# A change to a kernel

A Trainium2 kernel in raw Bass. Each change is traced through the code before it is run; then its result is given, and at the end why.

## The inputs

From the reference program:

~~~python
D_MODEL = 1024
BATCH = 1
SEQ = 256
DEPTH = 2
N_A_LAYERS = DEPTH // 2
N_B_LAYERS = DEPTH - N_A_LAYERS
CONV_WIDTH = 3
D_FF = ((8 * D_MODEL // 3 + 127) // 128) * 128
HEAD_DIM = 128
N_HEADS = D_MODEL // HEAD_DIM
BLOCK_SIZE = 256
TOP_K_BLOCKS = 3
Q_CHUNK = 128
EPS = 1e-6
kernel_name = "yoco_shortconv_moba_convffn"
_drawn_inputs = setup_inputs
def setup_inputs(seed: int = 0) -> dict:
    key = jax.random.key(seed)
    ks = jax.random.split(key, 16)
    D, F = D_MODEL, D_FF
    def nrm(k, shape, fan_in):
        return jax.random.normal(k, shape, jnp.float32) * (fan_in ** -0.5)
    def gain(k, shape):
        return 1.0 + 0.05 * jax.random.normal(k, shape, jnp.float32)
    return {
        "x": jax.random.normal(ks[0], (BATCH, SEQ, D), jnp.float32),
        "norm_mix": gain(ks[1], (DEPTH, D)),
        "norm_ffn": gain(ks[2], (DEPTH, D)),
        "ffn_w_up": nrm(ks[3], (DEPTH, D, 2 * F), D),
        "ffn_conv": nrm(ks[4], (DEPTH, CONV_WIDTH, F), CONV_WIDTH),
        "ffn_conv_b": 0.01 * jax.random.normal(ks[5], (DEPTH, F), jnp.float32),
        "ffn_w_down": nrm(ks[6], (DEPTH, F, D), F),
        "a_w_in": nrm(ks[7], (N_A_LAYERS, D, 3 * D), D),
        "a_conv": nrm(ks[8], (N_A_LAYERS, CONV_WIDTH, D), CONV_WIDTH),
        "a_w_out": nrm(ks[9], (N_A_LAYERS, D, D), D),
        "kv_norm": gain(ks[10], (D,)),
        "w_kv": nrm(ks[11], (D, 2 * D), D),
        "b_w_q": nrm(ks[12], (N_B_LAYERS, D, D), D),
        "b_w_o": nrm(ks[13], (N_B_LAYERS, D, D), D),
        "final_norm": gain(ks[14], (D,)),
    }
def setup_inputs(seed=0):
    import zlib
    import numpy as np
    out = dict(_drawn_inputs(seed))
    spreads = {}
    factors = {'ffn_conv_b': 8.0, 'kv_norm': 3.929}
    for name, (base, spread) in spreads.items():
        noise = np.random.default_rng([zlib.crc32(name.encode()), seed]).standard_normal(out[name].shape)
        drawn = base * np.exp(spread * noise) if base else spread * noise
        out[name] = __import__('jax').numpy.asarray(drawn.astype(out[name].dtype))
    for name, factor in factors.items():
        out[name] = (out[name] * factor).astype(out[name].dtype)
    return out
~~~

## The kernel

This version passes the check below. Parts that the changes do not touch are left out, as marked.

~~~python
from contextlib import ExitStack
import concourse.bass as bass
from concourse import mybir
F32 = mybir.dt.float32
F32R = mybir.dt.float32r
ALU = mybir.AluOpType
ACT = mybir.ActivationFunctionType
AX_X = mybir.AxisListType.X
P = 128
EPS = 1e-6
RAW = 6
SPLIT = 3
MASKED = -1e30
def build(nc, x, norm_mix, norm_ffn, ffn_w_up, ffn_conv, ffn_conv_b, ffn_w_down,
          a_w_in, a_conv, a_w_out, kv_norm, w_kv, b_w_q, b_w_o, final_norm, out):
    _, S, D = x.shape
    F = ffn_conv.shape[2]
    KD = D // P
    NH = D // P
    TAPS = ffn_conv.shape[1]
    UNITS = F // (2 * P)
    FT = F // P
    COLS = KD * 256
    SCALE = float(P) ** -0.5
    SLOPE = [2.0 ** (-8.0 * (h + 1) / NH) for h in range(NH)]
    assert S == 2 * P and D == 1024 and UNITS * 2 * P == F and COLS == 2 * D and UNITS % 4 == 3
    A_IN, A_B, A_OUT = 0, KD, KD + KD // 2
    FFN = [A_OUT + KD // 2, 0]
# ... lines 29 to 37 left out
    AHEAD = [FFN[0] + 1, V0 + 1, FFN[1] + 1]
# ... lines 39 to 73 left out
    out_rows = out[0].rearrange("(t p) n -> p t n", p=P)
    with ExitStack() as ctx:
        def sb(name, shape, dt=F32):
            return ctx.enter_context(nc.sbuf_tensor(name, shape, dt))
        def sem(name):
            return ctx.enter_context(nc.semaphore(name))
        raw = sb("raw", [P, RAW, COLS])
        wgt = sb("wgt", [P, 2, SPLIT + 1, COLS], F32R)
        xs = sb("xs", [P, 2, D])
        hA = sb("hA", [P, 2, KD, S], F32R)
        mix_hi = sb("mix_hi", [P, KD, S], F32R)
        mix_lo = sb("mix_lo", [P, KD, S], F32R)
        v_hi = sb("v_hi", [P, 2, D], F32R)
        v_lo = sb("v_lo", [P, 2, D], F32R)
        kq_hi = sb("kq_hi", [P, 2, 2, 512], F32R)
        kq_lo = sb("kq_lo", [P, 2, 2, 512], F32R)
        pt_hi = sb("pt_hi", [P, 2, 384], F32R)
        pt_lo = sb("pt_lo", [P, 2, 384], F32R)
        scratch = sb("scratch", [P, 2 * D])
        gain = sb("gain", [P, D])
        dist = sb("dist", [P, 384])
        ident = sb("ident", [P, P])
        par_rows = sb("par_rows", [P, 3, P])
        a_par = sb("a_par", [P, (TAPS + 1) * KD])
        g_par = sb("g_par", [P, KD])
        inv_ms = sb("inv_ms", [P, 2])
        f_par = sb("f_par", [P, 2, (TAPS + 1) * FT + KD])
        sumsq = sb("sumsq", [P, 2, 2])
        msq = sb("msq", [P, 2, 2])
        tail_sq = sb("tail_sq", [P, 1])
# ... lines 104 to 109 stand in the diff
        rinv = sb("rinv", [P, 2, 2])
        hB = wgt[:, :, SPARE, :].rearrange("p a (k n) -> p a k n", k=KD)
        normed = scratch[:].rearrange("p (t n) -> p t n", t=2)
        inv_all = dist[:, 0:S]
        x_scaled = scratch[:].rearrange("p (h t k n) -> p h t k n", h=2, t=2, k=4)
        conv_out = scratch[:].rearrange("p (f n) -> p f n", f=KD)
        glu = scratch[:, 0:1024].rearrange("p (b e n) -> p b e n", b=2, e=2)
        logits = scratch[:, 0:768].rearrange("p (e n) -> p e n", e=2)
        opening = scratch[:, 1024:2048].rearrange("p (t n) -> p t n", t=2)
        whole = scratch[:, 1024:2048].rearrange("p (b e n) -> p b e n", b=2, e=2)
        a_whole = gain[:].rearrange("p (b e n) -> p b e n", b=2, e=2)
        act_hi = kq_hi[:].rearrange("p a b n -> p (a b n)").rearrange("p (u e n) -> p u e n", u=4, e=2)
        act_lo = kq_lo[:].rearrange("p a b n -> p (a b n)").rearrange("p (u e n) -> p u e n", u=4, e=2)
        pair = [ctx.enter_context(nc.psum_tensor(f"pair{i}", [P, 2, 512], F32)) for i in range(2)]
        acc = [[ctx.enter_context(nc.psum_tensor(f"acc{t}{h}", [P, 512], F32)) for h in range(2)] for t in range(2)]
        by_rows = [pair[t][:, 0, :] for t in range(2)]
        tr = [pair[h][:, 1, :] for h in range(2)]
        main = [pair[b][:, :, 0:256] for b in range(2)]
        cross = [pair[b][:, :, 256:512] for b in range(2)]
# ... lines 129 to 131 left out
        gained = sem("gained")
# ... lines 133 to 135 left out
        zeroed = sem("zeroed")
# ... lines 137 to 140 left out
        slot_done = sem("slot_done")
# ... lines 142 to 153 left out
        ms_part = sem("ms_part")
        ms_full = sem("ms_full")
        rstd_ready = sem("rstd_ready")
# ... lines 157 to 180 left out
        f_sum = sem("f_sum")
# ... lines 182 to 197 left out
        exp_ready = sem("exp_ready")
        rinv_ready = sem("rinv_ready")
        probs_ready = sem("probs_ready")
        probs_T = sem("probs_T")
        pt_hi_ready = sem("pt_hi_ready")
        pt_lo_ready = sem("pt_lo_ready")
        heads_out = sem("heads_out")
        stored = sem("stored")
        tail_done = sem("tail_done")
        tail_x = sem("tail_x")
# ... lines 208 to 213 stand in the diff
        STAT = [0, 1, 2, 2, 3, 4]
        GAIN = [norm_mix[0], norm_ffn[0], kv_norm, norm_mix[1], norm_ffn[1], final_norm]
        HID = [hA, hA, hA, hB, hA]
        LAST = [A_OUT + KD // 2 - 1, FFN[0] + 3 * UNITS - 1, O0 + KD // 2 - 1, FFN[1] + 3 * UNITS - 1]
        GAINED = [1, 4, 5]
        def turned(n, t, h):
            return step4(n if n < 3 else n - 1, t, h)
        def by_feature(t, h):
            return normed[:, t, 512 * h:512 * h + 512].rearrange("p (k n) -> p k n", k=4)
        def step4(n, t, h):
            return 4 * n + 2 * t + h + 1
        def start_step(t, h):
            return 2 * h + t + 1
        BY_HALF = [(t, h) for h in range(2) for t in range(2)]
        def a_turn(i, b):
            return 2 * i + b + 1
        def f_turn(l, j, b):
# ... lines 231 to 236 stand in the diff
            def load(s, src, turn=None):
                if s >= RAW:
                    sp.wait_ge(w_lo_ready, after(s - RAW + 1, turn, TURN))
                if s == RAW:
                    sp.wait_ge(early_lo, 1)
                sp.dma_start(raw[:, s % RAW, :].rearrange("p (k n) -> p k n", k=src.shape[1]), src).then_inc(landed[s % RAW], 16)
            def wide(w, c0):
                return w[:, :, bass.ds(c0, 256)]
            def ffn_loads(l, j, turn=None):
                s, at = gate_slot(l, j), after(j, turn, LOOPED)
# ... lines 247 to 250 left out
            def ffn_stream(l):
                for j in range(3):
                    ffn_loads(l, j)
                with sp.Fori(0, TURNS) as turn:
                    for j in range(3, 3 + LOOPED):
                        ffn_loads(l, j, turn)
                for i in range(2):
                    j = UNITS - 2 + i
                    load(FFN[l] + 3 * UNITS - 2 + i, down_rows[l][:, 2 * j:2 * j + 2, :])
            def x_block(t, h):
                sp.dma_start(xs[:, t, 512 * h:512 * h + 512], x_rows[:, t, 512 * h:512 * h + 512]).then_inc(x_in[t][h], 16)
            def first_quarter(q):
                part = raw[:, 0, :].rearrange("p (q k n) -> p q k n", q=4, n=256)[:, q]
                sp.dma_start(part, in_rows[:, 2 * q:2 * q + 2, D:D + 256]).then_inc(first_landed[q] if q < 3 else landed[0], 16)
# ... lines 265 to 273 left out
            for g, landing in enumerate((second_landed, landed[1])):
                sp.dma_start(halves[:, g], in_rows[:, 4 * g:4 * g + 4, 2 * D:2 * D + 256]).then_inc(landing, 16)
                if g == 0:
                    sp.dma_start(par_rows[KD:(TAPS + 1) * KD, 0, :],
                                 a_conv[0].rearrange("t (k n) -> (t k) n", n=P)).then_inc(par_in, 16)
                    for l in range(2):
                        sp.dma_start(par_rows[0:TAPS * FT, 1 + l, :],
                                     ffn_conv[l].rearrange("t (k n) -> (t k) n", n=P)).then_inc(par_in, 16)
                        sp.dma_start(par_rows[TAPS * FT:(TAPS + 1) * FT, 1 + l, :],
                                     ffn_conv_b[l].rearrange("(k n) -> k n", n=P)).then_inc(par_in, 16)
                    for l, weight in enumerate((kv_norm, norm_mix[1])):
                        sp.dma_start(par_rows[(TAPS + 1) * FT:(TAPS + 1) * FT + KD, 1 + l, :],
                                     weight.rearrange("(k n) -> k n", n=P)).then_inc(par_in, 16)
            load(2, wide(in_rows, D + 256))
            load(3, wide(in_rows, 2 * D + 256))
            for i in range(2, KD // 2):
                load(A_IN + 2 * i, wide(in_rows, D + 256 * i))
                load(A_IN + 2 * i + 1, wide(in_rows, 2 * D + 256 * i))
# ... lines 292 to 294 left out
                load(A_OUT + i, aout_rows[:, 2 * i:2 * i + 2, :])
            ffn_stream(0)
            for i in range(KD // 2):
                load(V0 + i, wide(kv_rows, D + 256 * (0, 1, 3, 2)[i]))
            for i in range(KD // 2):
                load(KQ0 + 2 * i, wide(kv_rows, 256 * i))
                load(KQ0 + 2 * i + 1, wide(q_rows, 256 * i))
            for i in range(KD // 2):
                load(O0 + i, o_rows[:, 2 * i:2 * i + 2, :])
            ffn_stream(1)
            for h in range(2):
# ... lines 306 to 315 stand in the diff
                pool.wait_ge(ms_full, 2 * z + t + 1)
# ... lines 317 to 323 stand in the diff
            early = [w[:, 0:COLS // 4] for w in split_slot(0)]
            pool.tensor_tensor(early[1], raw[:, 0, 0:COLS // 4], early[0].bitcast(F32), ALU.subtract).then_inc(early_lo, 1)
            for t in range(2):
                root(0, t)
            pool.wait_ge(inv_all_ready, 1)
            for i in range(KD // 2):
                pool.wait_ge(a_sum, a_turn(i, 0))
                c = a_whole[:, 0]
                pool.tensor_tensor(c, c, inv_all.unsqueeze(1).to_broadcast([P, 2, S]), ALU.mult).then_inc(c_scaled, 1)
            pool.wait_ge(c_scaled, KD // 2)
            pool.iota(dist[:, 0:128], pattern=[[1, 128]], base=0, channel_multiplier=-1,
# ... lines 335 to 348 stand in the diff
                act.wait_ge(landed[s % RAW], after(16 * (s // RAW + 1), turn, 16 * (TURN // RAW)))
                if s >= SPLIT:
                    act.wait_ge(slot_done, after(before(s) + 1, turn, TURN))
                act.activation(split_slot(s)[0], raw[:, s % RAW, :], ACT.Copy).then_inc(w_hi_ready, 2 if s + 1 in AHEAD else 1)
            def hi_ahead(o):
                s = AHEAD[o]
                act.wait_ge(landed[s % RAW], 16 * (s // RAW + 1))
                if o == 2:
                    act.wait_ge(slot_done, O0)
                act.activation(split_slot(s)[0], raw[:, s % RAW, :], ACT.Copy).then_inc(ahead_hi, 1)
            def square(z, t, h):
                part = xs[:, t, 512 * h:512 * h + 512]
                if z:
                    act.wait_ge(x_new, step4(z - 1, t, h))
                    spare = acc[t][h][:]
                else:
# ... lines 365 to 367 left out
                    spare = gain[:, 0:512]
                act.activation(spare, part, ACT.Square, accum_out=sumsq[:, t, h:h + 1]).then_inc(squared, 1)
            def start_hi(t, h):
                act.wait_ge(normed_ready, start_step(t, h))
                act.activation(hA[:, 0, 4 * h:4 * h + 4, P * t:P * t + P], x_scaled[:, h, t],
                               ACT.Copy).then_inc(h_hi_ready, 1)
            def h_hi(n, t, h):
                if n == 2:
                    act.wait_ge(kv_scaled, 2 * t + h + 1)
                elif n == 3:
                    act.wait_ge(normed_ready, step4(3, t, h))
# ... lines 379 to 381 left out
                act.activation(HID[n][:, 0, 4 * h:4 * h + 4, P * t:P * t + P], part, ACT.Copy).then_inc(h_hi_ready, 1)
            def load_gain(n):
                if n > 1:
                    act.wait_ge(normed_ready, step4(GAINED[GAINED.index(n) - 1], 1, 1))
                else:
                    act.wait_ge(gated, KD // 2)
                act.dma_start(gain[:], GAIN[n].rearrange("(a n) -> a n", a=1).to_broadcast([P, D])).then_inc(gain_in, 16)
# ... lines 389 to 402 left out
            def shared_boundary():
# ... lines 404 to 410 left out
                act.wait_ge(rstd_ready, 6)
                act.wait_ge(x_new, step4(1, 1, 1))
                act.activation(normed[:, 1, 512:], xs[:, 1, 512:], ACT.Copy, scale=rstd[:, 1:2]).then_inc(late_normed, 1)
                for h in range(2):
                    h_hi(2, 1, h)
            def copy_opening(s, t, o, r):
                if t:
                    act.wait_ge(slot_done, s + 2)
                else:
                    act.wait_ge(rows_done, r)
                act.activation(opening[:, t, :], by_rows[t], ACT.Copy).then_inc(opening_copied, 1)
            def tap_zero(l, j, gate, turn=None):
                g = glu[:, j % 2]
                for e in range(2):
                    f = after(2 * j + e, turn, 2 * LOOPED)
                    ins = act.activation(g[:, e, :], gate[:, e, :], ACT.Identity,
                                         bias=f_par[:, l, bass.ds(f + TAPS * FT, 1)],
                                         scale=f_par[:, l, bass.ds(f + (TAPS - 1) * FT, 1)])
# ... lines 429 to 433 left out
            def acts(U, j, turn=None):
                act.wait_ge(act_full, after(U + 1, turn, LOOPED))
                act.activation(act_hi[:, j % 4], glu[:, j % 2], ACT.Copy).then_inc(act_hi_ready, 1)
            def unit(l, j, turn=None):
# ... lines 438 to 440 left out
                act.wait_ge(slot_done, after(s + 1, turn, TURN))
                if U:
                    act.wait_ge(conv_op, after(4 * U, turn, 4 * LOOPED))
                act.activation(whole[:, 0], cross[0], ACT.Copy).then_inc(f_cross, 1)
                hi(s + 3, turn)
                act.wait_ge(f_sum, after(f_turn(l, j, 0), turn, 2 * LOOPED))
                tap_zero(l, j, whole[:, 0], turn)
                silu(U, j, turn)
                act.wait_ge(slot_done, after(s + 2, turn, TURN))
                act.wait_ge(act_full, after(U, turn, LOOPED))
                act.activation(whole[:, 1], cross[1], ACT.Copy).then_inc(f_cross, 1)
# ... lines 452 to 471 left out
            def exp(h):
                e = h % 2
                act.wait_ge(nbias_ready, h + 1)
                for t, cols in ((0, slice(0, 128)), (1, slice(128, 384))):
                    act.activation(logits[:, e, cols], logits[:, e, cols], ACT.Exp, bias=nbias[:, e, t:t + 1],
                                   scale=SCALE, accum_out=psums[:, e, t:t + 1]).then_inc(exp_ready, 1)
            def kq_copy(i):
                act.wait_ge(slot_done, KQ0 + i + 1)
                if i >= 2:
                    act.wait_ge(kq_lo_ready, i - 1)
                else:
                    act.wait_ge(h_lo_ready, step4(3, 1, i))
                act.activation(whole[:, i % 2], cross[i % 2], ACT.Copy).then_inc(kq_cross, 1)
            def kq(i):
                act.wait_ge(kq_sum, i + 1)
                act.activation(kq_hi[:, i // 2 % 2, i % 2, :].rearrange("p (e n) -> p e n", e=2), whole[:, i % 2],
                               ACT.Copy).then_inc(kq_hi_ready, 1)
            def v(q, t):
                if t:
                    act.wait_ge(slot_done, V0 + 2 * q + 2)
                else:
                    act.wait_ge(rows_done, 2 + q)
                act.activation(v_hi[:, t, 512 * q:512 * q + 512], by_rows[t], ACT.Copy).then_inc(v_hi_ready, 1)
            def first_quarter_hi(q):
                act.wait_ge(*((first_landed[q], 16) if q < 3 else (landed[0], 16)))
                part = slice(q * COLS // 4, (q + 1) * COLS // 4)
                act.activation(split_slot(0)[0][:, part], raw[:, 0, part],
                               ACT.Copy).then_inc(first_hi if q < 3 else w_hi_ready, 1)
            def second_half_hi(g):
                act.wait_ge(*((landed[1], 16) if g else (second_landed, 16)))
                part = slice(g * COLS // 2, (g + 1) * COLS // 2)
                act.activation(split_slot(1)[0][:, part], raw[:, 1, part],
                               ACT.Copy).then_inc(w_hi_ready if g else second_hi, 1)
# ... lines 505 to 519 left out
            def mixer_cross(i, b):
                if i < KD // 2:
                    act.wait_ge(slot_done, A_IN + 2 * i + b + 1)
# ... lines 523 to 526 left out
                else:
                    act.wait_ge(slot_done, A_B + 2 * (i - KD // 2) + b + 1)
                    k = 2 * (i - KD // 2) + b
                    act.wait_ge(*((gated, k - 1) if k >= 2 else (a_conv_done, KD) if k else (cx_ready, KD // 2)))
                act.activation(a_whole[:, b], cross[b], ACT.Copy).then_inc(a_cross, 1)
# ... lines 532 to 534 left out
            act.activation(inv_all, acc[0][0][:, 0:S], ACT.Copy).then_inc(inv_all_ready, 1)
# ... lines 536 to 543 left out
            def mixed(i):
                act.wait_ge(gated, i + 1)
                act.activation(mix_hi[:, 2 * i:2 * i + 2, :], conv_out[:, 2 * i:2 * i + 2, :],
                               ACT.Copy).then_inc(mix_hi_ready, 1)
# ... lines 548 to 578 left out
            def heads_probs(p):
                for e in range(2):
                    act.wait_ge(probs_T, 2 * p + e + 1)
                    act.activation(pt_hi[:, e, :], head_bank(2 * p + e)[:, 0:384], ACT.Copy).then_inc(pt_hi_ready, 1)
            def heads_mixed(p):
                for e in range(2):
                    act.wait_ge(heads_out, 2 * p + e + 1)
                    act.activation(mix_hi[:, 2 * p + e, :], head_bank(2 * p + e)[:, 0:256], ACT.Copy).then_inc(mix_hi_ready, 1)
# ... lines 587 to 604 left out
            heads_mixed(NH // 2 - 1)
            hi(FFN[1])
            boundary(2, 4)
            ffn(1)
            def last_boundary():
                def scale_first(h):
                    cols = slice(512 * h, 512 * h + 512)
                    act.wait_ge(gained, step4(GAINED.index(5), 0, h))
                    act.activation(normed[:, 0, cols], normed[:, 0, cols], ACT.Copy, scale=rstd[:, 0:1]).then_inc(normed_ready, 1)
                for h in range(2):
                    square(4, 0, h)
                act.wait_ge(rstd_ready, 9)
# ... lines 617 to 631 stand in the diff
            def lo(s, turn=None):
                dve.wait_ge(w_hi_ready, after(s + 1, turn, TURN))
                whi, wlo = split_slot(s)
                dve.tensor_tensor(wlo, raw[:, s % RAW, :], whi.bitcast(F32),
                                  ALU.subtract).then_inc(w_lo_ready, 2 if s + 1 in AHEAD else 1)
            def lo_half(s, g):
                dve.wait_ge(w_hi_ready, s + 1)
                whi, wlo = [w[:, g * COLS // 2:(g + 1) * COLS // 2] for w in split_slot(s)]
                ins = dve.tensor_tensor(wlo, raw[:, s % RAW, g * COLS // 2:(g + 1) * COLS // 2], whi.bitcast(F32), ALU.subtract)
                if g:
                    ins.then_inc(w_lo_ready, 1)
            def lo_ahead(o):
                dve.wait_ge(ahead_hi, o + 1)
                whi, wlo = split_slot(AHEAD[o])
                dve.tensor_tensor(wlo, raw[:, AHEAD[o] % RAW, :], whi.bitcast(F32), ALU.subtract).then_inc(ahead_lo, 1)
            def residual(r, t, h):
                dve.wait_ge(*((slot_done, LAST[r] + 1) if t and h else (acc_done, 3 * r + 2 * t + h + 1)))
                part = xs[:, t, 512 * h:512 * h + 512]
                if r:
                    dve.tensor_tensor(part, part, acc[t][h][:], ALU.add).then_inc(x_new, 1)
                else:
                    dve.wait_ge(rstd_ready, t + 1)
                    dve.scalar_tensor_tensor(out=part, in0=acc[t][h][:], scalar=rstd[:, t:t + 1], in1=part,
                                             op0=ALU.mult, op1=ALU.add).then_inc(x_new, 1)
            def mean_square(z, t):
                dve.wait_ge(squared, step4(z, t, 0) if z else start_step(t, 0))
                dve.tensor_scalar(msq[:, t, 0:1], sumsq[:, t, 0:1], 1.0 / D, EPS, ALU.mult, ALU.add).then_inc(ms_part, 1)
                dve.wait_ge(squared, step4(z, t, 1) if z else start_step(t, 1))
                dve.wait_ge(ms_part, 2 * z + t + 1)
                dve.tensor_scalar(msq[:, t, 1:2], sumsq[:, t, 1:2], 1.0 / D, msq[:, t, 0:1],
                                  ALU.mult, ALU.add).then_inc(ms_full, 1)
            def apply_gain(n, t, h):
                dve.wait_ge(gain_in, 16 * (GAINED.index(n) + 1))
                dve.wait_ge(x_new, step4(STAT[n] - 1, t, h))
                cols = slice(512 * h, 512 * h + 512)
                dve.tensor_tensor(normed[:, t, cols], xs[:, t, cols], gain[:, cols], ALU.mult).then_inc(gained, 1)
            def normalise(n, t):
                dve.wait_ge(rstd_ready, 2 * STAT[n] + t + 1)
                for h in range(2):
                    cols = slice(512 * h, 512 * h + 512)
                    if n == 2:
                        dve.wait_ge(x_new, step4(1, t, h))
                        dve.tensor_scalar(normed[:, t, cols], xs[:, t, cols], rstd[:, t:t + 1], None,
                                          ALU.mult).then_inc(normed_ready, 1)
                    else:
                        dve.wait_ge(gained, step4(GAINED.index(n), t, h))
                        dve.tensor_scalar(normed[:, t, cols], normed[:, t, cols], rstd[:, t:t + 1], None,
                                          ALU.mult).then_inc(normed_ready, 1)
            def feature_scale(n, t):
                for h in range(2):
                    dve.wait_ge(x_T, step4(2, t, h))
                    if n == 3:
                        dve.wait_ge(h_lo_ready, step4(2, t, h))
                    at = (TAPS + 1) * FT + 4 * h
                    weights = f_par[:, n - 2, at:at + 4].unsqueeze(2).to_broadcast([P, 4, P])
                    dve.tensor_tensor(by_feature(t, h), acc[t][h][:].rearrange("p (k n) -> p k n", k=4), weights,
                                      ALU.mult).then_inc(kv_scaled if n == 2 else normed_ready, 1)
            def h_lo(n, t):
                for h in range(2):
                    dve.wait_ge(h_hi_ready, step4(n, t, h))
# ... lines 692 to 695 left out
            def shared_boundary():
# ... lines 697 to 705 left out
                dve.wait_ge(rstd_ready, 6)
                dve.tensor_scalar(normed[:, 1, 0:512], xs[:, 1, 0:512], rstd[:, 1:2], None, ALU.mult).then_inc(normed_ready, 2)
# ... lines 708 to 727 left out
            def taps(l, j, gate, turn=None):
                U, g = l * UNITS + j, glu[:, j % 2]
                dve.wait_ge(tap0, after(U + 1, turn, LOOPED))
                for back in (1, 2):
                    for e in range(2):
# ... lines 733 to 735 left out
                        dst = g[:, e, back:S]
                        dve.scalar_tensor_tensor(out=dst, in0=gate[:, e, 0:S - back],
                                                 scalar=f_par[:, l, bass.ds(f + (TAPS - 1 - back) * FT, 1)],
                                                 in1=dst, op0=ALU.mult, op1=ALU.add).then_inc(conv_op, 1)
            def glued(l, j, up, turn=None):
                U, g = l * UNITS + j, glu[:, j % 2]
                dve.wait_ge(silu_done, after(U + 1, turn, LOOPED))
                dve.tensor_tensor(g, g, up, ALU.mult).then_inc(act_full, 1)
# ... lines 744 to 748 left out
            def unit(l, j, turn=None):
# ... lines 750 to 752 left out
                dve.wait_ge(f_cross, after(f_turn(l, j, 0), turn, 2 * LOOPED))
                dve.tensor_tensor(whole[:, 0], whole[:, 0], main[0], ALU.add).then_inc(f_sum, 1)
                lo(s + 3, turn)
                taps(l, j, whole[:, 0], turn)
                dve.wait_ge(f_cross, after(f_turn(l, j, 1), turn, 2 * LOOPED))
                dve.tensor_tensor(whole[:, 1], whole[:, 1], main[1], ALU.add).then_inc(f_sum, 1)
                dve.wait_ge(f_sum, after(f_turn(l, j, 1), turn, 2 * LOOPED))
# ... lines 760 to 779 left out
            def a_whole_sum(i, b):
                dve.wait_ge(a_cross, a_turn(i, b))
                dve.tensor_tensor(a_whole[:, b], a_whole[:, b], main[b], ALU.add).then_inc(a_sum, 1)
            c_all, cx = a_whole[:, 0], a_whole[:, 1]
            def conv_a(i):
                dve.wait_ge(a_sum, a_turn(i, 1))
                dve.wait_ge(c_scaled, i + 1)
                dve.tensor_tensor(cx, c_all, cx, ALU.mult).then_inc(cx_ready, 1)
                dve.wait_ge(cx_ready, i + 1)
                for e in range(2):
                    f = 2 * i + e
                    tap = [a_par[:, (c + 1) * KD + f:(c + 1) * KD + f + 1] for c in range(TAPS)]
                    dve.tensor_scalar(conv_out[:, f, :], cx[:, e, :], tap[2], None, ALU.mult).then_inc(a_conv_op, 1)
                    dve.wait_ge(a_conv_op, 2 * f + 1)
                    dve.scalar_tensor_tensor(out=conv_out[:, f, 1:S], in0=cx[:, e, 0:S - 1], scalar=tap[1],
                                             in1=conv_out[:, f, 1:S], op0=ALU.mult, op1=ALU.add).then_inc(a_conv_op, 1)
                    dve.wait_ge(a_conv_op, 2 * f + 2)
                    dve.scalar_tensor_tensor(out=conv_out[:, f, 2:S], in0=cx[:, e, 0:S - 2], scalar=tap[0],
                                             in1=conv_out[:, f, 2:S], op0=ALU.mult, op1=ALU.add).then_inc(a_conv_done, 1)
            def gate_a(k):
# ... lines 800 to 803 left out
                dst = conv_out[:, 2 * k:2 * k + 2, :]
                dve.tensor_tensor(dst, dst, a_whole[:, b], ALU.mult).then_inc(gated, 1)
# ... lines 806 to 809 left out
            def kq_whole(i):
                dve.wait_ge(kq_cross, i + 1)
                dve.tensor_tensor(whole[:, i % 2], whole[:, i % 2], main[i % 2], ALU.add).then_inc(kq_sum, 1)
            def kq(i):
                dve.wait_ge(kq_hi_ready, i + 1)
                parts = [k[:, i // 2 % 2, i % 2, :].rearrange("p (e n) -> p e n", e=2) for k in (kq_hi, kq_lo)]
                dve.tensor_tensor(parts[1], whole[:, i % 2], parts[0].bitcast(F32), ALU.subtract).then_inc(kq_lo_ready, 1)
            def v(q, t):
                dve.wait_ge(v_hi_ready, 2 * q + t + 1)
                cols = slice(512 * q, 512 * q + 512)
                dve.tensor_tensor(v_lo[:, t, cols], by_rows[t], v_hi[:, t, cols].bitcast(F32),
                                  ALU.subtract).then_inc(v_lo_ready, 1)
            def row_max(h):
                e = h % 2
                dve.wait_ge(scores_ready, h + 1)
                dve.scalar_tensor_tensor(out=logits[:, e, :], in0=dist[:], scalar=SLOPE[h] / SCALE, in1=head_bank(h)[:, 0:384],
                                         op0=ALU.mult, op1=ALU.add).then_inc(logits_ready, 1)
# ... lines 827 to 830 left out
                dve.tensor_scalar(nbias[:, e, :], mx[:, e, :], -SCALE, None, ALU.mult).then_inc(nbias_ready, 1)
            def normal_probs(h):
# ... lines 833 to 836 left out
                for t, cols in ((0, slice(0, 128)), (1, slice(128, 384))):
                    dve.tensor_scalar(logits[:, e, cols], logits[:, e, cols], rinv[:, e, t:t + 1], None,
                                      ALU.mult).then_inc(probs_ready, 1)
            def scaled(t, h):
                dve.wait_ge(x_T, start_step(t, h))
                weights = g_par[:, 4 * h:4 * h + 4].unsqueeze(2).to_broadcast([P, 4, P])
                dve.tensor_tensor(x_scaled[:, h, t], acc[t][h][:].rearrange("p (k n) -> p k n", k=4), weights,
                                  ALU.mult).then_inc(normed_ready, 1)
            def start_lo(t, h):
                dve.wait_ge(h_hi_ready, start_step(t, h))
                cols = slice(P * t, P * t + P)
                dve.tensor_tensor(hA[:, 1, 4 * h:4 * h + 4, cols], x_scaled[:, h, t],
                                  hA[:, 0, 4 * h:4 * h + 4, cols].bitcast(F32), ALU.subtract).then_inc(h_lo_ready, 1)
            def first_quarter_lo(q):
                dve.wait_ge(*((first_hi, q + 1) if q < 3 else (w_hi_ready, 1)))
                whi, wlo = [w[:, q * COLS // 4:(q + 1) * COLS // 4] for w in split_slot(0)]
                dve.tensor_tensor(wlo, raw[:, 0, q * COLS // 4:(q + 1) * COLS // 4], whi.bitcast(F32),
                                  ALU.subtract).then_inc(first_lo if q < 3 else w_lo_ready, 1)
            def second_half_lo(g):
                dve.wait_ge(*((w_hi_ready, 2) if g else (second_hi, 1)))
                whi, wlo = [w[:, g * COLS // 2:(g + 1) * COLS // 2] for w in split_slot(1)]
# ... lines 858 to 860 left out
            dve.tensor_copy(g_par[:], pair[1][:, 0, 0:KD]).then_inc(g_par_ready, 1)
# ... lines 862 to 876 left out
            dve.wait_ge(ms_full, 2)
            dve.reciprocal(inv_ms[:], msq[:, :, 1]).then_inc(inv_ready, 1)
# ... lines 879 to 882 left out
            dve.tensor_copy(a_par[:], acc[0][1][:, 0:(TAPS + 1) * KD]).then_inc(par_ready, 1)
            for l in range(2):
                dve.tensor_copy(f_par[:, l, :], acc[1][l][:, 0:(TAPS + 1) * FT + KD]).then_inc(par_ready, 1)
# ... lines 886 to 955 left out
            row_max(NH - 2)
            row_max(NH - 1)
            normal_probs(NH - 2)
            normal_probs(NH - 1)
            lo(O0 + 2)
            heads_probs(NH // 2 - 1)
            lo(O0 + 3)
            heads_mixed(NH // 2 - 1)
            lo_ahead(2)
            lo(FFN[1])
# ... lines 966 to 974 stand in the diff
                mean_square(4, 0)
# ... lines 976 to 1004 stand in the diff
            def split_matmul(dst, parts, first, last):
                (sh, sl), (mh, ml) = parts
                pe.matmul(dst, sh, mh, start=first, stop=False)
                pe.matmul(dst, sh, ml, start=False, stop=False)
                return pe.matmul(dst, sl, mh, start=False, stop=last)
            def wait_slot(s, turn=None):
                if s in AHEAD:
                    pe.wait_ge(ahead_lo, AHEAD.index(s) + 1)
                    return
                pe.wait_ge(w_lo_ready, after(s + 1, turn, TURN))
            def project(s, b, hid, halves):
                whi, wlo = split_slot(s)
                def both(e, first):
                    for k in range(KD):
                        w = slice(256 * k + P * e, 256 * k + P * e + P)
                        last = pe.matmul(pair[b][:, e, :].rearrange("p (a n) -> p a n", a=2), whi[:, w], hid[:, :, k, :],
                                         start=first and k == 0, stop=not first and k == KD - 1, skip_group_check=not first)
                    return last
                def narrow(e, first):
                    for k in range(KD):
                        w = slice(256 * k + P * e, 256 * k + P * e + P)
                        last = pe.matmul(pair[b][:, e, 0:S], wlo[:, w], hid[:, 0, k, :],
                                         start=first and k == 0, stop=k == KD - 1)
                    return last
                for turn_of, run in enumerate((narrow, both) if b else (both, narrow)):
# ... lines 1030 to 1032 left out
            def start_transposes(t, h):
                pe.wait_ge(x_in[t][h], 16)
                for k in range(4):
                    last = pe.transpose(acc[t][h][:, P * k:P * k + P],
                                        xs[:, t, 512 * h + P * k:512 * h + P * k + P], ident[:])
                last.then_inc(x_T, 1)
            def part_both(s, b, ks):
                whi = split_slot(s)[0]
                for e in range(2):
                    for k in ks:
                        w = slice(256 * k + P * e, 256 * k + P * e + P)
                        pe.matmul(pair[b][:, e, :].rearrange("p (a n) -> p a n", a=2), whi[:, w], hA[:, :, k, :],
                                  start=k == 0, stop=False)
            def part_narrow(s, b, ks):
                wlo = split_slot(s)[1]
# ... lines 1048 to 1052 left out
            def rows_of_two(s, t, n=None, late=None):
                tok = slice(P * t, P * t + P)
                a, b = sorted((place(s), place(s + 1)))
                dst = by_rows[t].rearrange("p (s n) -> p s n", s=2)
                for g in range(2):
                    for k in range(4 * g, 4 * g + 4):
# ... lines 1059 to 1061 left out
                        if n is not None and k % 4 == 0:
                            pe.wait_ge(h_hi_ready, step4(n, t, g))
                        for part in range(2):
                            pe.matmul(dst, hA[:, 0, k, tok], wgt[:, part, a:b + 1:b - a, w], start=k == 0 and part == 0, stop=False)
                    for k in range(4 * g, 4 * g + 4):
                        w = slice(256 * k, 256 * k + 256)
                        if n is not None and k % 4 == 0:
                            pe.wait_ge(h_lo_ready, step4(n, t, g))
                        last = pe.matmul(dst, hA[:, 1, k, tok], wgt[:, 0, a:b + 1:b - a, w], start=False, stop=k == KD - 1)
                return last
            def accumulate(s, left, t, e, first=False, closes=None):
# ... lines 1073 to 1076 left out
                for h in range(2):
                    pe.matmul(acc[t][h][:], ah, wl[h], start=False, stop=False)
                for h in range(2):
                    last = pe.matmul(acc[t][h][:], al, wh[h], start=False, stop=h == closes)
                return last
            def transposes(n, t):
                for h in range(2):
                    pe.wait_ge(*((late_normed, 1) if (n, t, h) == (2, 1, 1) else (normed_ready, step4(n, t, h))))
                    if n or t:
                        pe.wait_ge(h_lo_ready, step4(n, t, h) - 2)
                    for k in range(4):
                        last = pe.transpose((acc[t][h] if n == 2 else tr[h])[:, P * k:P * k + P],
                                            normed[:, t, 512 * h + P * k:512 * h + P * k + P], ident[:])
                    last.then_inc(x_T, 1)
            def accumulate_half(s, left, t, h, closes=True):
                whi, wlo = split_slot(s)
                for e in range(2):
                    act_parts = [part[:, P * t:P * t + P] for part in left[e]]
                    w = slice(D * e + 512 * h, D * e + 512 * h + 512)
                    last = split_matmul(acc[t][h][:], (act_parts, (whi[:, w], wlo[:, w])), False, closes and e == 1)
                return last
            def finish_last(sA, leftA, ready_A, leftB, ready_B):
                sB = sA + 1
                wait_slot(sA)
                pe.wait_ge(*ready_A)
                for e in range(2):
                    accumulate(sA, leftA, 0, e)
                wait_slot(sB)
                pe.wait_ge(*ready_B)
                for h in range(2):
# ... lines 1107 to 1121 stand in the diff
                wait_slot(sA)
                pe.wait_ge(*ready_A)
                for e in range(2):
                    accumulate(sA, leftA, 0, e)
                wait_slot(sB)
                pe.wait_ge(*ready_B)
                for h in range(2):
                    accumulate_half(sB, leftB, 0, h).then_inc(acc_done, 1)
                for e in range(2):
                    last = accumulate(sA, leftA, 1, e)
                last.then_inc(slot_done, 1)
                accumulate_half(sB, leftB, 1, 0).then_inc(acc_done, 1)
                transposes(n, 0)
                accumulate_half(sB, leftB, 1, 1).then_inc(slot_done, 1)
            def open_two(s, n):
# ... lines 1137 to 1139 left out
                rows_of_two(s, 1, n).then_inc(slot_done, 2)
            def turn_opening(o, t):
                pe.wait_ge(opening_copied, 2 * o + t + 1)
                for b in range(2):
                    for e in range(2):
                        last = pe.transpose(acc[0][b][:, 256 * e + P * t:256 * e + P * t + P],
# ... lines 1146 to 1148 left out
            def two_after_opening(s, o):
# ... lines 1150 to 1153 left out
                project(s, 0, hA, (1,)).then_inc(slot_done, 1)
                wide_slot(s + 1, 1, hA)
            def wide_slot(s, b, hid, turn=None):
                wait_slot(s, turn)
                project(s, b, hid, (0, 1)).then_inc(slot_done, 1)
            def deep_slot(s, left, first=False, turn=None, closes=None):
# ... lines 1160 to 1163 left out
                last.then_inc(slot_done, 1)
# ... lines 1165 to 1168 left out
            def gate_up(l, j, turn=None):
                s = gate_slot(l, j)
                for b in range(2):
                    pe.wait_ge(f_sum, after(f_turn(l, j - 1, b), turn, 2 * LOOPED))
# ... lines 1173 to 1177 left out
            def ffn(l, n):
# ... lines 1179 to 1181 left out
                pe.wait_ge(squared, step4(2 * l + 1, 1, 1))
# ... lines 1183 to 1199 left out
            pe.transpose(pair[1][:, 0, 0:KD], par_rows[0:KD, 0, :], ident[0:KD, 0:KD]).then_inc(g_par_T, 1)
# ... lines 1201 to 1222 left out
            first_narrow(3).then_inc(slot_done, 1)
# ... lines 1224 to 1239 left out
            last.then_inc(slot_done, 1)
# ... lines 1241 to 1259 left out
            rows_of_two(V0 + 2, 1).then_inc(slot_done, 2)
            wait_slot(KQ0)
            pe.wait_ge(v_lo_ready, 3)
            project(KQ0, 0, hA, (0, 1)).then_inc(slot_done, 1)
            pe.wait_ge(v_lo_ready, 4)
            pe.wait_ge(h_lo_ready, step4(3, 1, 1))
            wide_slot(KQ0 + 1, 1, hB)
            def scores(h):
                e, par = h % 2, h // 2 % 2
                dst = head_bank(h)
# ... lines 1270 to 1275 left out
                split_matmul(dst[:, P:3 * P], ([q[:, P:2 * P] for q in Q], K), True, True).then_inc(scores_ready, 1)
# ... lines 1277 to 1282 left out
            def weigh(h):
                e, dst = h % 2, head_bank(h)
# ... lines 1285 to 1289 left out
            pe.wait_ge(squared, step4(2, 1, 1))
            for p in range(NH // 2 - 1):
# ... lines 1292 to 1294 left out
                project(sK, 0, hA, (0, 1)).then_inc(slot_done, 1)
# ... lines 1296 to 1319 left out
            out_rows_of(0, 0).then_inc(slot_done, 1)
            transpose_probs(2 * p)
            transpose_probs(2 * p + 1)
            out_rows_of(1, 0).then_inc(slot_done, 1)
# ... lines 1324 to 1342 left out
~~~

## The check

Each version is built for the chip and then run in the instruction-level simulator with its race detector on. The run must end, and the outputs must be finite and agree with the reference within bounds. A version can fail by a data race, a semaphore race, a deadlock, NaN or inf, wrong values, a read of memory that it has not written, or a refusal by the build. The simulator fills memory that was never written with NaN and refuses most reads of bytes that still belong to an earlier tile.

## Change 1, to the kernel above

~~~diff
--- before.py
+++ after.py
@@ -104,6 +104,7 @@
         tail_ms = sb("tail_ms", [P, 1])
         rstd = sb("rstd", [P, 2])
         minus_half = sb("minus_half", [P, 1])
+        half = sb("half", [P, 1])
         mx = sb("mx", [P, 2, 2])
         nbias = sb("nbias", [P, 2, 2])
         psums = sb("psums", [P, 2, 2])
@@ -208,6 +209,7 @@
         tail_squared = sem("tail_squared")
         tail_ms_ready = sem("tail_ms_ready")
         tail_normed = sem("tail_normed")
+        tail_rooted = sem("tail_rooted")
         tail_scaled = sem("tail_scaled")
         def split_slot(s):
             return wgt[:, 0, place(s), :], wgt[:, 1, place(s), :]
@@ -231,6 +233,9 @@
             return 2 * (l * (UNITS - 1) + j - 1) + b + 1
         def head_bank(h):
             return pair[0][:, h % 2, :] if h >= NH - 2 else acc[h // 2 % 2][h % 2][:]
+        TAIL = 640
+        late = [pair[g][:, 0, 0:256] for g in range(2)]
+        tail_root = pair[1][:, 0, 256:257]
         block = ctx.enter_context(nc.Block())
         @block.sync
         def _(sp):
@@ -306,10 +311,9 @@
                 sp.wait_ge(normed_ready, step4(5, 0, h))
                 sp.dma_start(out_rows[:, 0, 512 * h:512 * h + 512],
                              normed[:, 0, 512 * h:512 * h + 512]).then_inc(stored, 16)
-            for h, cols in enumerate((slice(0, 512), slice(768, 1024))):
-                sp.wait_ge(tail_scaled, h + 1)
-                sp.dma_start(out_rows[:, 1, cols], normed[:, 1, cols]).then_inc(stored, 16)
-            sp.wait_ge(stored, 80)
+            sp.wait_ge(tail_scaled, 1)
+            sp.dma_start(out_rows[:, 1, 0:TAIL], normed[:, 1, 0:TAIL]).then_inc(stored, 16)
+            sp.wait_ge(stored, 64)
         @block.gpsimd
         def _(pool):
             def root(z, t):
@@ -317,7 +321,8 @@
                 pool.tensor_tensor(rstd[:, t:t + 1], msq[:, t, 1:2], minus_half[:], ALU.pow).then_inc(rstd_ready, 1)
             pool.memset(ident[:], 0.0).then_inc(zeroed, 1)
             pool.memset(minus_half[:], -0.5).then_inc(zeroed, 1)
-            pool.wait_ge(zeroed, 2)
+            pool.memset(half[:], 0.5).then_inc(zeroed, 1)
+            pool.wait_ge(zeroed, 3)
             pool.affine_select(out=ident[:], in_=ident[:], compare_op=ALU.not_equal, fill=1.0, base=0,
                                pattern=[[-1, P]], channel_multiplier=1).then_inc(consts, 1)
             pool.wait_ge(first_hi, 1)
@@ -335,14 +340,19 @@
                       allow_small_or_imprecise_dtypes=True).then_inc(zeroed, 1)
             pool.iota(dist[:, 128:384], pattern=[[1, 256]], base=-P, channel_multiplier=-1,
                       allow_small_or_imprecise_dtypes=True).then_inc(zeroed, 1)
-            pool.wait_ge(zeroed, 4)
+            pool.wait_ge(zeroed, 5)
             pool.affine_select(out=dist[:, 0:128], in_=dist[:, 0:128], compare_op=ALU.is_ge, fill=MASKED, base=0,
                                pattern=[[-1, 128]], channel_multiplier=1).then_inc(consts, 1)
             pool.affine_select(out=dist[:, 128:384], in_=dist[:, 128:384], compare_op=ALU.is_ge, fill=MASKED, base=P,
                                pattern=[[-1, 256]], channel_multiplier=1).then_inc(consts, 1)
-            for z in range(1, 5):
+            for z in range(1, 4):
                 root(z, 0)
                 root(z, 1)
+            root(4, 0)
+            pool.wait_ge(tail_ms_ready, 1)
+            pool.tensor_tensor(tail_root, tail_ms[:], half[:], ALU.pow).then_inc(tail_rooted, 1)
+            pool.wait_ge(tail_squared, 2)
+            pool.tensor_tensor(rstd[:, 1:2], msq[:, 1, 1:2], minus_half[:], ALU.pow).then_inc(rstd_ready, 1)
         @block.scalar
         def _(act):
             def hi(s, turn=None):
@@ -617,15 +627,18 @@
                 scale_first(0)
                 square(4, 1, 0)
                 act.wait_ge(tail_x, 2)
-                act.activation(acc[1][1][:, 0:256], xs[:, 1, 512:768], ACT.Square,
-                               accum_out=tail_sq[:]).then_inc(tail_squared, 1)
+                act.wait_ge(tail_done, 1)
+                act.activation(acc[1][1][:, 0:256], late[0], ACT.Square, accum_out=tail_sq[:]).then_inc(tail_squared, 1)
                 scale_first(1)
+                act.wait_ge(tail_rooted, 1)
+                act.wait_ge(slot_done, LAST[3] + 1)
+                act.activation(acc[1][0][:, 0:257], pair[1][:, 0, 0:257], ACT.Square, scale=float(D) ** -0.5,
+                               accum_out=msq[:, 1, 1:2]).then_inc(tail_squared, 1)
                 act.wait_ge(rstd_ready, 10)
-                act.wait_ge(gained, step4(GAINED.index(5), 1, 1))
-                act.activation(normed[:, 1, 512:768], normed[:, 1, 512:768], ACT.Copy,
-                               scale=rstd[:, 1:2]).then_inc(tail_normed, 1)
+                act.wait_ge(gained, step4(GAINED.index(5), 1, 2))
+                act.activation(normed[:, 1, TAIL:], normed[:, 1, TAIL:], ACT.Copy, scale=rstd[:, 1:2]).then_inc(tail_normed, 1)
                 act.wait_ge(tail_normed, 1)
-                act.dma_start(out_rows[:, 1, 512:768], normed[:, 1, 512:768]).then_inc(stored, 16)
+                act.dma_start(out_rows[:, 1, TAIL:], normed[:, 1, TAIL:]).then_inc(stored, 16)
             last_boundary()
         @block.vector
         def _(dve):
@@ -966,9 +979,13 @@
             boundary(2, 4)
             ffn(1)
             def last_boundary():
-                late = xs[:, 1, 512:1024]
+                def gain_late(g):
+                    cols = slice(512 + 256 * g, 768 + 256 * g)
+                    dve.tensor_tensor(normed[:, 1, cols], late[g], gain[:, cols], ALU.mult).then_inc(gained, 1)
                 dve.wait_ge(slot_done, LAST[3] - 1)
-                dve.tensor_tensor(late, late, acc[1][1][:], ALU.add).then_inc(tail_x, 1)
+                for g in range(2):
+                    dve.tensor_tensor(late[g], xs[:, 1, 512 + 256 * g:768 + 256 * g], acc[1][1][:, 256 * g:256 * g + 256],
+                                      ALU.add).then_inc(tail_x, 1)
                 residual(3, 0, 0)
                 residual(3, 0, 1)
                 apply_gain(5, 0, 0)
@@ -976,29 +993,19 @@
                 apply_gain(5, 0, 1)
                 residual(3, 1, 0)
                 apply_gain(5, 1, 0)
-                first, last = [xs[:, 1, 512 + 256 * g:768 + 256 * g] for g in range(2)]
-                dve.wait_ge(tail_x, 1)
                 dve.wait_ge(tail_done, 1)
-                dve.tensor_tensor(first, first, pair[0][:, 0, 0:256], ALU.add).then_inc(tail_x, 1)
-                dve.wait_ge(tail_x, 2)
-                dve.tensor_tensor(normed[:, 1, 512:768], first, gain[:, 512:768], ALU.mult).then_inc(gained, 1)
                 dve.wait_ge(squared, step4(4, 1, 0))
-                dve.tensor_scalar(msq[:, 1, 0:1], sumsq[:, 1, 0:1], 1.0 / D, EPS, ALU.mult, ALU.add).then_inc(ms_part, 1)
+                dve.tensor_scalar(msq[:, 1, 0:1], sumsq[:, 1, 0:1], EPS * D, None, ALU.add).then_inc(ms_part, 1)
                 dve.wait_ge(ms_part, 10)
                 dve.wait_ge(tail_squared, 1)
-                dve.tensor_scalar(tail_ms[:], tail_sq[:], 1.0 / D, msq[:, 1, 0:1], ALU.mult, ALU.add).then_inc(tail_ms_ready, 1)
+                dve.tensor_tensor(tail_ms[:], tail_sq[:], msq[:, 1, 0:1], ALU.add).then_inc(tail_ms_ready, 1)
+                gain_late(0)
                 dve.wait_ge(slot_done, LAST[3] + 1)
-                dve.tensor_tensor(last, last, pair[1][:, 0, 0:256], ALU.add).then_inc(tail_x, 1)
-                dve.wait_ge(tail_x, 3)
-                dve.wait_ge(tail_ms_ready, 1)
-                dve.tensor_tensor_reduce(out=dist[:, 0:256], in0=last, in1=last, scale=1.0 / D,
-                                         scalar=tail_ms[:], op0=ALU.mult, op1=ALU.add,
-                                         accum_out=msq[:, 1, 1:2]).then_inc(ms_full, 1)
+                gain_late(1)
                 dve.wait_ge(rstd_ready, 10)
-                dve.wait_ge(gained, step4(GAINED.index(5), 1, 0))
-                dve.tensor_scalar(normed[:, 1, 0:512], normed[:, 1, 0:512], rstd[:, 1:2], None, ALU.mult).then_inc(tail_scaled, 1)
-                dve.scalar_tensor_tensor(out=normed[:, 1, 768:1024], in0=last, scalar=rstd[:, 1:2], in1=gain[:, 768:1024],
-                                         op0=ALU.mult, op1=ALU.mult).then_inc(tail_scaled, 1)
+                dve.wait_ge(gained, step4(GAINED.index(5), 1, 1))
+                dve.tensor_scalar(normed[:, 1, 0:TAIL], normed[:, 1, 0:TAIL], rstd[:, 1:2], None,
+                                  ALU.mult).then_inc(tail_scaled, 1)
             last_boundary()
         @block.tensor
         def _(pe):
@@ -1107,15 +1114,14 @@
                     accumulate_half(sB, leftB, 0, h).then_inc(acc_done, 1)
                 accumulate_half(sA, leftA, 1, 0, closes=False)
                 accumulate_half(sB, leftB, 1, 0).then_inc(acc_done, 1)
-                pe.wait_ge(f_sum, f_turn(1, UNITS - 1, 1))
+                pe.wait_ge(tail_x, 2)
                 for g in range(2):
                     for s, left in ((sA, leftA), (sB, leftB)):
                         whi, wlo = split_slot(s)
                         for e in range(2):
                             act_parts = [part[:, P:2 * P] for part in left[e]]
                             w = slice(D * e + 512 + 256 * g, D * e + 768 + 256 * g)
-                            last = split_matmul(pair[g][:, 0, 0:256], (act_parts, (whi[:, w], wlo[:, w])),
-                                                s == sA and e == 0, s == sB and e == 1)
+                            last = split_matmul(late[g], (act_parts, (whi[:, w], wlo[:, w])), False, s == sB and e == 1)
                     last.then_inc(*((slot_done, 2) if g else (tail_done, 1)))
             def finish(sA, leftA, ready_A, leftB, ready_B, n):
                 sB = sA + 1
~~~

### Trace

1. The hunks in order.
 - Buffers: adds `half` [P,1] fp32 in SBUF.
 - Semaphores: adds `tail_rooted`.
 - Names: adds `TAIL = 640`; `late[g]` as `pair[g][:, 0, 0:256]`; `tail_root` as `pair[1][:, 0, 256:257]`. The last two are PSUM.
 - sync: two tail stores become one of columns 0:640; the final wait goes from 80 to 64.
 - gpsimd: a `half` memset; `zeroed` targets 3 and 5; `root(4, 1)` is replaced by a pow into `tail_root` and a pow into `rstd[:, 1:2]`.
 - scalar: squares `late[0]` into `acc[1][1]`, squares `pair[1][:, 0, 0:257]` into `acc[1][0]`, scales and stores 640:1024.
 - vector: `late[g]` is seeded with xs + acc[1][1]; the sums are kept in units of D; `gain_late` reads PSUM.
 - tensor: the wait becomes `tail_x` 2, and the tail matmuls into `late[g]` no longer start a group.

2. `half` and `zeroed`. Pool increments are ident 1, minus_half 2, half 3, then two iotas 4 and 5. `wait_ge(zeroed, 3)` and `wait_ge(zeroed, 5)` match those counts. `half` is written by the memset counted in the first three, before its only reader. The extra SBUF is 4 bytes per partition, so no sum is needed.

3. Stores. The printed tail has two sync stores of row tile 0 (h = 0, 1), one sync store of 0:640 and one act store of 640:1024. That is 4 × 16 = 64, matching `sp.wait_ge(stored, 64)`. The columns cover 0:1024 once. Closed.

4. `gained`. `GAINED.index(5)` is 2. `step4(2, t, h)` gives 9 and 10 for t = 0. Vector issues apply_gain (0,0) = 9, (0,1) = 10, (1,0) = 11, gain_late(0) = 12 and gain_late(1) = 13.
 - Act waits `step4(2, 1, 2)` = 8+2+2+1 = 13 before touching 640:1024, which needs both late pieces (512:768 and 768:1024).
 - Vector waits `step4(2, 1, 1)` = 12 before 0:640, which needs (1,0) and gain_late(0).
 - Do the two scalings overlap? 0:640 and 640:1024 are disjoint. Closed.

5. The seed and the accumulating matmuls. Vector, after `slot_done` at LAST[3] - 1, writes `late[g]` from `xs` (SBUF) and `acc[1][1]`. That is one PSUM input and a 4-byte PSUM output, both legal. PE waits `tail_x` 2, so both seeds land first.
 - Does the matmul add to the seed? `split_matmul(late[g], ..., False, ...)` has no start, so it adds only where the written bits are set; the Trainium skill's PSUM page says vector writes do not change the bits.
 - The last printed writers of these banks are the `project` matmuls. For b = 0, `both` starts with `whi` and covers all 512 columns; `narrow` then follows with no start. For b = 1, `narrow` starts over 0:256 and `both` follows. Either way columns 0:256 have their bits set at the end.
 - Does any transpose touch bank 0 of a pair after that? `transposes` writes `tr[h]`, which is `pair[h][:, 1, :]`, another bank.
 - The seed is therefore added to, as far as the printed lines show.

6. The removed wait `f_sum, f_turn(1, UNITS - 1, 1)`. It kept the PE from overwriting main[1] before vector had read it. The seed ops now stand after that sum in vector's program, and PE waits for both seeds through `tail_x` 2. The scalar reads of `cross` precede the `f_sum` increments through `f_cross`. Vector's own wait for that `f_sum` count in `unit` stands between, so its later write of `late` follows the earlier read of `main`. Closed.

7. The arithmetic of the mean. `msq[:, 1, 0:1]` = sumsq + EPS·D. `tail_ms` = tail_sq + that. `tail_root` is intended as its square root. The scalar Square with scale D^-0.5 over 257 columns then sums (late[1]² + root²)/D, the full mean square plus EPS. The pow -0.5 then gives 1/rms. `accum_out` lands in `msq[:, 1, 1:2]`, and pool waits `tail_squared` 2 for it. The values are sound if `tail_root` can be written.

8. Waits for a cycle. Vector gives tail_ms_ready after tail_squared 1; scalar gives that after tail_done, which PE gives after g = 0. Pool then gives tail_rooted; scalar squares after slot_done LAST[3] + 1; pool gives rstd_ready 10. `root(4, 0)` supplies 9, as 2·4 + 0 + 1 needs. No cycle appears. `ms_full` loses its tenth increment, and its only printed waiter for 10 was `root(4, 1)`, now gone.

9. Operand legality of the new pool instruction: `pool.tensor_tensor(tail_root, tail_ms[:], half[:], ALU.pow).then_inc(tail_rooted, 1)`. The output is `pair[1][:, 0, 256:257]`, and `pair` is made by `nc.psum_tensor(f"pair{i}", [P, 2, 512], F32)`. So a GpSimd instruction has a PSUM destination.
 - Is there a route from GpSimd to PSUM? The Trainium skill's PSUM page says GpSimd has no PSUM port for read or write, and that any GpSimd op with a PSUM operand fails the back end's BIR verifier.
 - Every other printed pool operand is SBUF: ident, minus_half, half, raw, wgt, a_whole (a view of gain), dist, msq, tail_ms, rstd. This is the first to touch PSUM.
 - It sits outside any condition and is emitted once in every build. The check builds the kernel for the chip, so the refusal comes before any cycle is simulated.

10. Remaining places, briefly. After `slot_done` reaches LAST[3] + 1, scalar's Square reads bank 0 of `pair[1]` while vector's `gain_late(1)` reads the same bank. No printed wait orders them. The skill counts two engines reading one bank and quadrant at once as a collision. The pool write would also share that bank with the PE matmuls of g = 1, because pool waits only for `tail_ms_ready`, which follows tail_done (g = 0). These are possible bank conflicts, and would matter only if the kernel built.

11. Weighing. The PSUM destination on the GpSimd instruction is certain on every schedule and is met at build time. The bank overlaps of step 10 come later. Counts, coverage and arithmetic close. The forecast is that the build refuses the kernel at the write of `tail_root`.

Verdict before the run: the build refuses it (chance of passing: 3 in 100).

### Result

The version was refused by the build.

~~~text
ValueError: I-496 (InstTensorTensor): outs[0], tensor 'pair1', is in PSUM, which the Pool engine (nc.gpsimd) cannot read or write, and the compiler refuses it. Issue this instruction on nc.vector or nc.scalar, or give it a tensor in SBUF
  line 1347, in kernel: build(nc, *args)
  line 317, in build: @block.gpsimd
  line 353, in _: pool.tensor_tensor(tail_root, tail_ms[:], half[:], ALU.pow).then_inc(tail_rooted, 1)
~~~

## Trying a fix

Step 9 found this fault: the message names `outs[0]`, tensor `pair1`, written by Pool at line 353, and that is `tail_root`. The root has to be computed into SBUF and moved by an engine with a PSUM port. Scalar serves, since it consumes the value. Step 10's unordered bank reads are mended too.

~~~diff
--- before.py
+++ after.py
@@ -351,5 +351,5 @@
             root(4, 0)
             pool.wait_ge(tail_ms_ready, 1)
-            pool.tensor_tensor(tail_root, tail_ms[:], half[:], ALU.pow).then_inc(tail_rooted, 1)
+            pool.tensor_tensor(tail_ms[:], tail_ms[:], half[:], ALU.pow).then_inc(tail_rooted, 1)
             pool.wait_ge(tail_squared, 2)
             pool.tensor_tensor(rstd[:, 1:2], msq[:, 1, 1:2], minus_half[:], ALU.pow).then_inc(rstd_ready, 1)
@@ -633,4 +633,6 @@
                 act.wait_ge(tail_rooted, 1)
                 act.wait_ge(slot_done, LAST[3] + 1)
+                act.activation(tail_root, tail_ms[:], ACT.Copy).then_inc(tail_rooted, 1)
+                act.wait_ge(tail_rooted, 2)
                 act.activation(acc[1][0][:, 0:257], pair[1][:, 0, 0:257], ACT.Square, scale=float(D) ** -0.5,
                                accum_out=msq[:, 1, 1:2]).then_inc(tail_squared, 1)
@@ -1002,4 +1004,5 @@
                 gain_late(0)
                 dve.wait_ge(slot_done, LAST[3] + 1)
+                dve.wait_ge(tail_squared, 2)
                 gain_late(1)
                 dve.wait_ge(rstd_ready, 10)
~~~

Pool now touches only SBUF. Scalar writes `tail_root` after the last matmul, and `tail_rooted` 2 orders that write before the 257-column Square. `gain_late(1)` follows the Square; the Square waits for neither it nor its count, so no cycle arises. Space is unchanged. The main risk is a second fault so far hidden: the matmuls into `late[g]` continue without a start, after an earlier group closed, and may meet the group check. Chance of passing: 72 in 100.

The patched version stopped with an error in the simulator.

~~~text
RuntimeError: I-6038: start=False matmul into pair0 outside an open accumulation group in that PSUM bank (none started, already stopped, or the data belongs to another group): missing start=True?
~~~

### A second try, on top of the first

The first fault is gone: the build accepted Pool's SBUF root. A second one that it hid now shows. I-6038 names a start=False matmul into `pair0` outside an open group. That is `split_matmul(late[0], ..., False, ...)`: change 1 replaced its start, `s == sA and e == 0`, by False and seeded `late[g]` from vector instead. The last `project` group there had stopped before vector summed `main`, and a vector write opens no group. The Trainium skill's PSUM page gives the rule: vector writes leave the written bits alone, and a nonzero seed goes through an identity matmul with the start flag or is added after evacuation. So each `late[g]` needs a group opened by PE that carries the seed. Vector keeps xs + acc[1][1] in `xs`, and `ident` brings it in. The loop over g mends `pair1` too. Skipping the group check would only hide the fault.

~~~diff
--- before.py
+++ after.py
@@ -987,6 +987,6 @@
                 dve.wait_ge(slot_done, LAST[3] - 1)
                 for g in range(2):
-                    dve.tensor_tensor(late[g], xs[:, 1, 512 + 256 * g:768 + 256 * g], acc[1][1][:, 256 * g:256 * g + 256],
-                                      ALU.add).then_inc(tail_x, 1)
+                    part = xs[:, 1, 512 + 256 * g:768 + 256 * g]
+                    dve.tensor_tensor(part, part, acc[1][1][:, 256 * g:256 * g + 256], ALU.add).then_inc(tail_x, 1)
                 residual(3, 0, 0)
                 residual(3, 0, 1)
@@ -1120,4 +1120,5 @@
                 pe.wait_ge(tail_x, 2)
                 for g in range(2):
+                    pe.matmul(late[g], ident[:], xs[:, 1, 512 + 256 * g:768 + 256 * g], start=True, stop=False)
                     for s, left in ((sA, leftA), (sB, leftB)):
                         whi, wlo = split_slot(s)
~~~

Each `late[g]` group now starts with ident times the seed, continues through twelve matmuls and stops at sB, e = 1. `tail_x` 2 orders both seeds, and vector's earlier reads of `main`, before PE. No count or space changes. `tail_root` is written only after the last stop, so the cleared bits do not touch it. The new risks are the plain fp32 matmul beside F32R ones in one group, and a further hidden race in the tail. Chance of passing: 80 in 100.

The patched version passed the check.

The pass confirms that both faults are gone; the patched version was not run on a chip. It cures them, keeping the 257-column Square. It gives up the seed written straight into PSUM, and `gain_late(1)` no longer overlaps that Square. No run tested the added wait `tail_squared` 2 alone. "needs a group opened by PE that carries the seed" overstates: the group must be opened unless the matmuls skip the group check, and the seed could also be added after the sum leaves PSUM. "The root has to be computed into SBUF" overstates as well: an engine with a PSUM port that computes a square root, such as scalar, could write it there. "Skipping the group check would only hide the fault" overstates too. By the printed `project` lines the written bits of columns 0:256 are set, and by the skill's rule a matmul without the start flag would then add to the seed, so wrong values on a chip are not shown. Lines left out could change those bits.

## Why change 1 failed

GpSimd has no access to PSUM: the PSUM page of the Trainium skill says so, and that the verifier rejects a GpSimd op with a PSUM operand. Before the change every printed pool operand lay in SBUF.

The second rule came from the simulator: a matmul without the start flag must continue a group that is still open, unless it skips the group check. Before the change the first tail matmul of each g opened its own group with `s == sA and e == 0`.

On a chip. The build refuses this version, so no program exists and nothing reaches a chip.

The trace in hindsight. The forecast was right, by the true cause. Step 9 decided it, by asking which memory `tail_root` lies in and which engine writes it.

Step 5 looked at the written bits and did not ask whether a group was still open, which the `skip_group_check` argument in `project` hints at. The first try's run stopped there. It settles the group check, not what the written bits held, since the patched version opens the group anew. Step 10's first conflict, unordered reads of one bank by `gain_late(1)` and the scalar Square, was reported by no run. The patched version orders them through `tail_squared` 2. Step 10's pool write beside the matmuls is gone too: scalar writes `tail_root` after the last of them.

To carry over. When a change gives a gpsimd instruction a new operand name, resolve that name to its allocation: if it is a view of a `psum_tensor`, the build refuses the kernel whatever the waits say. When it drops the start flag of a matmul, find the open group that the matmul continues, unless it skips the group check: a seed written by vector opens none.
